# A change to a kernel

A Trainium2 kernel in Tile for eight cores. Each change is traced through the code before it is run; then its result is given, and at the end why.

## The inputs

From the reference program:

~~~python
D_MODEL = 1024
BATCH = 1
SEQ = 1024
DEPTH = 1
GRID_W = 64
CTX_LEN = 256
N_MOD = 6
D_MIX = D_MODEL
D_REC = D_MIX // 2
REC_HEADS = 8
REC_HEAD_DIM = D_REC // REC_HEADS
CONV_W = 4
LRU_C = 8.0
D_POOL = D_MIX // 4
POOL_WINDOWS = (2, 4, 8, 16)
POOL_GROUP = D_POOL // len(POOL_WINDOWS)
D_FOUR = D_MIX - D_REC - D_POOL
FOUR_HEADS = 4
FOUR_HEAD_DIM = D_FOUR // FOUR_HEADS
D_IN = 2 * D_REC + D_POOL + D_FOUR
N_GROUPS = 4
EXPERTS_PER_GROUP = 4
N_EXPERTS = N_GROUPS * EXPERTS_PER_GROUP
TOP_K_EXPERT = 2
D_EXPERT = 512
EPS = 1e-6
kernel_name = 'hybrid_rglru_pool_fourier_hmoe_dit'
~~~

The reference program's inputs, by name, type and shape, before any split over the cores:

~~~text
x: bfloat16 [1, 1024, 1024]
c: bfloat16 [1, 1024]
ctx: bfloat16 [1, 256, 1024]
c_ctx: bfloat16 [1024]
mod_w: bfloat16 [1, 1024, 6144]
mod_b: bfloat16 [1, 6144]
norm_mix_g: bfloat16 [1, 1024]
norm_ffn_g: bfloat16 [1, 1024]
w_in: bfloat16 [1, 1024, 1536]
conv_w: bfloat16 [1, 4, 512]
conv_b: bfloat16 [1, 512]
rec_gate_a_w: bfloat16 [1, 2, 8, 64, 64]
rec_gate_a_b: bfloat16 [1, 2, 512]
rec_gate_x_w: bfloat16 [1, 2, 8, 64, 64]
rec_gate_x_b: bfloat16 [1, 2, 512]
rec_lambda: bfloat16 [1, 2, 512]
pool_w: bfloat16 [1, 4, 64, 64]
pool_scale: bfloat16 [1, 256]
fourier_w: bfloat16 [1, 4, 64, 64]
w_out: bfloat16 [1, 1024, 1024]
router_group_w: bfloat16 [1, 1024, 4]
router_group_b: bfloat16 [1, 4]
router_expert_w: bfloat16 [1, 1024, 16]
router_expert_b: bfloat16 [1, 16]
expert_w_gate: bfloat16 [1, 16, 1024, 512]
expert_w_up: bfloat16 [1, 16, 1024, 512]
expert_w_down: bfloat16 [1, 16, 512, 1024]
final_norm_g: bfloat16 [1024]
~~~

## The kernel

This version passes the check below. Parts that the changes do not touch are left out, as marked.

~~~python
from contextlib import ExitStack
import numpy as np
import concourse.bass as bass
from concourse import mybir
ALL = ("core_a", "core_b", "hbm")
GRP = ("core_a", "core_b")
CAP = 64
def input_shard_spec():
    return {
        "x": (None, ALL, None),
        "ctx": (None, ALL, None),
        "c": (None, ALL),
        "c_ctx": (ALL,),
        "mod_w": (None, ALL, None),
        "conv_w": (None, None, ALL),
        "conv_b": (None, ALL),
        "rec_gate_a_w": (None, None, ALL, None, None),
        "rec_gate_a_b": (None, None, ALL),
        "rec_gate_x_w": (None, None, ALL, None, None),
        "rec_gate_x_b": (None, None, ALL),
        "rec_lambda": (None, None, ALL),
        "pool_w": (None, GRP, None, "hbm"),
        "pool_scale": (None, ALL),
        "fourier_w": (None, GRP, None, "hbm"),
        "expert_w_gate": (None, ALL, None, None),
        "expert_w_up": (None, ALL, None, None),
        "expert_w_down": (None, ALL, None, None),
    }
def _tables():
    p = np.arange(128)[:, None]
    k = np.arange(1024)[None, :]
    th = 2 * np.pi * ((k * p) % 1024) / 1024
    cosm = np.cos(th).reshape(128, 128, 8).transpose(0, 2, 1)
    sinm = np.sin(th).reshape(128, 128, 8).transpose(0, 2, 1)
    trig = np.stack([cosm, sinm], axis=1)
    thi = trig.astype(np.float16)
    trig = np.stack([thi, (trig - thi).astype(np.float16)], axis=1)
    d = np.arange(64)
    ph = 2 * np.pi * ((d[:, None] * d[None, :]) % 64) / 64
    dq = np.zeros((64, 8, 2, 64), np.float32)
    for q in range(8):
        ang = ph + 2 * np.pi * q / 8
        dq[:, q, 0] = np.cos(ang)
        dq[:, q, 1] = -np.sin(ang)
    bm = np.zeros((4, 1024, 1024), np.float32)
    ic = np.zeros((4, 1024), np.float32)
    for g, w in enumerate((2, 4, 8, 16)):
        def band(n):
            t = np.arange(n)
            lo = np.clip(t - w // 2, 0, n)
            hi = np.clip(t + (w - w // 2), 0, n)
            return ((t[:, None] >= lo[None, :]) & (t[:, None] < hi[None, :])).astype(np.float32), hi - lo
        rb, rc = band(16)
        cb, ccn = band(64)
        cnt = (rc[:, None] * ccn[None, :]).reshape(1024).astype(np.float32)
        bm[g] = np.einsum("ab,cd->acbd", rb, cb).reshape(1024, 1024) - np.diag(cnt)
        ic[g] = 1.0 / cnt
    return trig, dq, bm, ic
def kernel(tc, ins, outs):
    nc = tc.nc
    BF, F32, F16 = mybir.dt.bfloat16, mybir.dt.float32, mybir.dt.float16
    A, OP, AX = mybir.ActivationFunctionType, mybir.AluOpType, mybir.AxisListType
    G8 = [list(range(8))]
# ... lines 64 to 72 left out
    t_iota = nc.inline_tensor(
        np.tile(np.arange(CAP, dtype=np.float32), (128, 16)).astype(bfnp), name="t_iota")
    pid = nc.sync.partition_id()
    grp = pid // 2
    mm = nc.tensor.matmul
    V, S, P = nc.vector, nc.scalar, nc.gpsimd
    def act(out, in_, func=A.Copy, **kw):
        return S.activation(out=out, in_=in_, func=func, **kw)
    def exchange(out, in_, **kw):
        with tc.collective(replica_groups=G8, shared_outs=[out], sems=1) as cc:
            (r,) = cc.sems
            inc = cc.remote_dma_broadcast_einops(out, in_, remote_sem=r, **kw)
            cc.wait_inc(r, inc, acquire=[out])
        return cc
    def after(inst, *deps):
        for d in deps:
            if d is not None:
                tc.add_manual_dep(inst.ins, d.ins.name, mybir.DependencyInfo(
                    mybir.DependencyClass.Sync, mybir.DependencyReason.DATA), reason="order")
        return inst
    perm = tc.sbuf_pool(name="perm", bufs=1)
    psum = tc.psum_pool(name="ps", bufs=8)
    with perm as pp, psum as ps:
        def bank(shape=(128, 512), dt=F32, name="bk"):
            return ps.tile(list(shape), dt, name=name, tag="bk")
        idf = pp.tile([128, 128], F32, name="idf")
        idb = pp.tile([128, 128], BF, name="idb")
        onesf = pp.tile([128, 128], F32, name="onesf")
        onesb = pp.tile([128, 128], F16, name="onesb")
        mhalf = pp.tile([128, 16], F32, name="mhalf")
        vec = pp.tile([128, 128], F32, name="vec")
        wo = pp.tile([128, 8, 1024], BF, name="wo")
        wrf = pp.tile([128, 8, 20], F32, name="wrf")
        rbias = pp.tile([128, 20], F32, name="rbias")
        bcg = pp.tile([128, 1024], F32, name="bcg")
        bcr = pp.tile([128, 3, 1024], BF, name="bcr")
        bcv = [bcg[:], bcr[:, 0], bcr[:, 1], bcr[:, 2]]
        fgb = pp.tile([128, 1024], BF, name="fgb")
        xh = pp.tile([128, 1024], BF, name="xh")
        yrecv = pp.tile([128, 8, 2, 128], F16, name="yrecv")
        tri = pp.tile([128, 128], BF, name="tri")
        iota = pp.tile([128, 16, CAP], BF, name="iota")
        with tc.sbuf_pool(name="stA", bufs=1) as pa, ExitStack() as stack:
            mw = pp.tile([128, 6144], BF, name="mw", tag="t3")
            stg = pa.tile([64, 128], BF, name="stg")
            stb = pa.tile([32, 128], BF, name="stb")
            ch = pa.tile([32, 1024], BF, name="ch")
            cT = pa.tile([128, 2], BF, name="cT")
# ... lines 121 to 140 left out
            wi = pa.tile([128, 8, 128], BF, name="wi")
            wi2 = pa.tile([128, 8, 128], BF, name="wi2")
# ... lines 143 to 147 left out
            gab = pa.tile([128, 64], BF, name="gab")
            gxb = pa.tile([128, 64], BF, name="gxb")
            nc.sync.dma_start(out=gab[:], in_=ins["rec_gate_a_w"].rearrange("o d h i j -> (o d h i) j"))
            nc.sync.dma_start(out=gxb[:], in_=ins["rec_gate_x_w"].rearrange("o d h i j -> (o d h i) j"))
            pwf = pa.tile([128, 64], BF, name="pwf")
            nc.sync.dma_start(out=pwf[0:64, 0:32], in_=ins["fourier_w"][0, 0])
            nc.sync.dma_start(out=pwf[64:128, 0:32], in_=ins["pool_w"][0, 0])
            xTt = pp.tile([128, 2, 8, 4, 160], BF, name="xTt", tag="t1")
            xTa = [xTt[:, h] for h in range(2)]
            rcv1 = pa.tile([128, 8, 16, 2], F32, name="rcv1")
            rcv2 = pa.tile([128, 8, 32, 1], F32, name="rcv2")
            rbc = pa.tile([128, 8, 160], F32, name="rbc")
            cc = stack.enter_context(tc.collective(
                replica_groups=G8, shared_outs=[rcv1[:], xTt[:], rbc[:], rcv2[:], yrecv[:]], sems=6))
            slots = list(cc.sems)
            def xchg(out, in_, **kw):
                r = slots.pop(0)
                inc = cc.remote_dma_broadcast_einops(out, in_, remote_sem=r, **kw)
                trig = cc.last_trigger
                cc.wait_inc(r, inc, acquire=[out])
                return trig
            V.memset(onesf[:], 1.0)
            V.memset(onesb[:], 1.0)
            P.memset(mhalf[:], -0.5)
            c32 = pa.tile([128, 2], F32, name="c32")
            sc = pa.tile([128, 8], F32, name="sc")
# ... lines 174 to 176 left out
            cs = pa.tile([128, 2, 2], F16, name="cs")
            V.tensor_scalar(out=cs[:, :, 0], in0=sc[:, 2:4], scalar1=0.5, scalar2=None, op0=OP.mult)
            V.scalar_tensor_tensor(out=cs[:, :, 1], in0=sc[:, 2:4], scalar=0.5, in1=cs[:, :, 0], op0=OP.mult, op1=OP.subtract)
            def mod_part(rcv, ct0, nct, ncv, name):
                pm = bank((128, nct, ncv, 2), F32)
                for ct in range(nct):
                    mm(pm[:, ct], lhsT=mw[:, (ct0 + ct) * 128:(ct0 + ct + 1) * 128], rhs=cs[:, 0:ncv], start=True, stop=True)
                snd = pa.tile([128, nct, ncv], F32, name=name + "s", tag="snd")
                V.tensor_reduce(out=snd[:], in_=pm[:], axis=AX.X, op=OP.add)
                return xchg(rcv[:], snd[:], repeat="R p a c -> S p R a c")
            def mod_sum(rcv, ct0, nct, ncv, name):
                res = pa.tile([128, nct, ncv], F32, name=name)
                V.tensor_reduce(out=res[:], in_=rcv[:].rearrange("p r a c -> p a c r"), axis=AX.X, op=OP.add)
                V.tensor_tensor(out=res[:], in0=res[:],
                                in1=vec[:, ct0:ct0 + nct].unsqueeze(2).broadcast_to([128, nct, ncv]), op=OP.add)
                return res
            mod_part(rcv1, 0, 16, 2, "mod1")
            xl = [pa.tile([128, 4, 160], BF, name="xl%d" % h) for h in range(2)]
# ... lines 195 to 205 left out
            ss = pa.tile([128, 8], F32, name="ss")
            junk = pa.tile([128, 1024], BF, name="junk", tag="jk")
# ... lines 208 to 212 left out
            rdg = pa.tile([128, 160], F32, name="rdg", tag="rw")
# ... lines 214 to 218 left out
            rls = pa.tile([128, 160], F32, name="rls")
            V.tensor_copy(out=rls[:], in_=pr[:])
            trig_r = xchg(rbc[:], rls[:], repeat="R p f -> S p R f")
            chain = [trig_r, trig_r]
            def bulk(out, in_):
                d = after(nc.sync.dma_start(out=out, in_=in_), chain[-2])
                chain.append(d)
                return d
            bulk(mw[:, 2048:4096], ins["mod_w"][0, :, 2048:4096])
            bulk(mw[:, 4096:6144], ins["mod_w"][0, :, 4096:6144])
            dqt = pa.tile([64, 8, 2, 64], F32, name="dqt", tag="dq")
            bulk(dqt[:], t_dq[:, :])
            trg = pa.tile([128, 2, 2, 8, 128], F16, name="trg")
            bulk(trg[:, 0], t_trig[:, 0:2048])
            bulk(trg[:, 1], t_trig[:, 2048:4096])
            gli = pa.tile([128, 1024], F32, name="gli")
            gel, icb = gli[0:64, :], gli
            bulk(icb[64:96, :], t_ic[bass.ds(grp, 1), :].partition_broadcast(32))
            bmt = pa.tile([128, 8, 1024], BF, name="bmt", tag="t2")
# ... lines 238 to 242 left out
            wr = pa.tile([128, 8, 20], BF, name="wr")
            bulk(wr[:, :, 0:4], ins["router_group_w"][0].rearrange("(k p) e -> p k e", p=128))
            bulk(wr[:, :, 4:20], ins["router_expert_w"][0].rearrange("(k p) e -> p k e", p=128))
            rb = pa.tile([128, 20], BF, name="rb")
# ... lines 247 to 251 left out
            wu = pp.tile([128, 2, 8, 512], BF, name="wu")
            for e in range(2):
                for q in range(2):
                    bulk(wu[:, e, q * 4:q * 4 + 4], ins["expert_w_up"][0, e, q * 512:(q + 1) * 512].rearrange("(k p) h -> p k h", p=128))
            tp = bank((128, 64), BF)
            nc.tensor.transpose(tp[:], stg[:], idb[0:64, 0:64])
            V.tensor_copy(out=vec[:, 0:64], in_=tp[:])
# ... lines 259 to 262 left out
            sv = pa.tile([128, 16], F32, name="sv")
# ... lines 264 to 280 left out
            gs = pa.tile([128, 8, 2], F32, name="gs")
            V.scalar_tensor_tensor(out=gs[:], in0=mod1[:, 8:16], scalar=1.0,
                                   in1=vec[:, 48:56].unsqueeze(2).broadcast_to([128, 8, 2]), op0=OP.add, op1=OP.mult)
            whl = pa.tile([128, 2, 8, 128], F16, name="whl", tag="a1")
            whl2 = pa.tile([128, 2, 8, 128], F16, name="whl2", tag="a2")
            whc = pa.tile([128, 2, 8, 64], F16, name="whc", tag="a3")
# ... lines 287 to 291 left out
            sh = pa.tile([128, 8, 2, 2], F16, name="sh")
# ... lines 293 to 296 left out
            pz2 = [bank((128, 4, 128), F32) for _ in range(2)]
            def zmm(pz, mt, n, ks):
                for k in ks:
                    for h in range(2):
                        mm(pz[:], lhsT=(whl, whl2)[mt][:, h, k], rhs=xTa[k // 4][:, n * 4:n * 4 + 4, k % 4, 32:160],
                           start=(k == 0 and h == 0), stop=(k == 7 and h == 1))
            def zc(half):
                for k in range(half * 4, half * 4 + 4):
                    for h in range(2):
                        mm(pzc[:], lhsT=whc[:, h, k], rhs=xTa[half][:, :, k % 4, 0:32], start=(k == 0 and h == 0), stop=(k == 7 and h == 1))
# ... lines 307 to 314 left out
            zb = pa.tile([128, 2, 2], F32, name="zb")
            V.tensor_reduce(out=zb[:], in_=pb[:].rearrange("p m h c -> p m c h"), axis=AX.X, op=OP.add)
            mod_part(rcv2, 16, 32, 1, "mod2")
            wd = pp.tile([128, 2, 4, 1024], BF, name="wd", tag="t3")
# ... lines 319 to 321 left out
            pw32 = pa.tile([128, 32], F32, name="pw32")
            after(V.tensor_copy(out=pw32[:], in_=pwf[:, 0:32]), gs_i)
            Gr = pa.tile([128, 57, 64], F16, name="Gr")
            Gl = pa.tile([64, 57, 64], F16, name="Gl")
# ... lines 326 to 330 left out
            Gf = pa.tile([64, 32], F32, name="Gf")
# ... lines 332 to 339 left out
            wab = pa.tile([128, 2, 128], F32, name="wab")
# ... lines 341 to 344 left out
            nb = pa.tile([128, 2], F32, name="nb")
            zb2 = pa.tile([128, 2], F32, name="zb2")
# ... lines 347 to 349 left out
            zxc = pa.tile([64, 259], F32, name="zxc")
            zx = pa.tile([128, 515], F32, name="zx")
# ... lines 352 to 355 left out
            cb = pa.tile([128, 4], F32, name="cb")
# ... lines 357 to 360 left out
            u = pa.tile([128, 1280], F32, name="u")
            u2 = pa.tile([128, 512], F32, name="u2", tag="jk")
            def r4(ap):
                return ap.rearrange("p (r t) -> p r t", t=128)
            def conv(eng, dst, src, p0, n, bcol):
                np_ = slice(0, p0)
                eng.tensor_scalar(out=dst, in0=src[:, 0:n], scalar1=vec[np_, 66:67],
                                  scalar2=cb[np_, bcol:bcol + 1], op0=OP.mult, op1=OP.add)
                for t in range(1, 4):
                    eng.scalar_tensor_tensor(out=dst, in0=src[:, t:t + n], scalar=vec[np_, 66 + t:67 + t],
                                             in1=dst, op0=OP.mult, op1=OP.add)
# ... lines 372 to 383 left out
            zg = pa.tile([128, 1024], F32, name="zg")
# ... lines 385 to 387 left out
            CH = ((0, 256), (256, 512), (768, 512))
            thr = pa.tile([128, 1280], F32, name="thr", tag="a1")
            thx = pa.tile([128, 1280], F32, name="thx", tag="a2")
            av = pa.tile([128, 1280], F32, name="av", tag="a3")
# ... lines 392 to 404 left out
            zpf = pa.tile([128, 1024], F32, name="zpf")
# ... lines 406 to 414 left out
            ysend = pa.tile([128, 8, 2, 128], F16, name="ysend")
            yf32 = pa.tile([128, 1024], F32, name="yf32")
# ... lines 417 to 424 left out
            zst = pa.tile([128, 1024], F16, name="zst")
# ... lines 426 to 434 left out
            Tsb = pa.tile([128, 2, 8, 2, 32], F16, name="Tsb")
# ... lines 436 to 452 left out
            uw = pa.tile([128, 2, 8, 32], F16, name="uw")
# ... lines 454 to 466 left out
            gs2 = pa.tile([128, 8], F32, name="gs2")
            V.scalar_tensor_tensor(out=gs2[:], in0=mod2[:, 16:24, 0], scalar=1.0, in1=vec[:, 56:64], op0=OP.add, op1=OP.mult)
            m2h = pa.tile([128, 5, 8], F16, name="m2h")
            for vi, colv in enumerate((mod2[:, 0:8, 0], mod2[:, 8:16, 0], gs2[:], mod2[:, 24:32, 0])):
                P.tensor_copy(out=m2h[:, vi], in_=colv)
            P.tensor_tensor(out=m2h[:, 4], in0=mod2[:, 0:8, 0], in1=m2h[:, 0], op=OP.subtract)
            for vi in range(4):
                pv = [bank() for _ in range(2)]
                parts = (0, 4) if vi == 0 else (vi,)
                for k in range(8):
                    for pi, part in enumerate(parts):
                        mm(pv[k // 4][:, (k % 4) * 128:(k % 4 + 1) * 128], lhsT=m2h[:, part, k:k + 1].broadcast_to([128, 128]),
                           rhs=idb[:], start=(pi == 0), stop=(pi == len(parts) - 1))
                for n in range(2):
                    after(act(bcv[vi][:, n * 512:(n + 1) * 512], pv[n][:]), y_last)
            wr32 = pa.tile([128, 8, 20], F32, name="wr32", tag="rw")
            P.tensor_copy(out=wr32[:], in_=wr[:])
# ... lines 484 to 488 left out
            wg = pp.tile([128, 2, 8, 512], BF, name="wg", tag="t1")
            for e in range(2):
                for q in range(2):
                    bulk(wg[:, e, q * 4:q * 4 + 4], ins["expert_w_gate"][0, e, q * 512:(q + 1) * 512].rearrange("(k p) h -> p k h", p=128))
            for e in range(2):
                for q in range(2):
                    bulk(wd[:, e, q * 2:q * 2 + 2], ins["expert_w_down"][0, e, q * 256:(q + 1) * 256].rearrange("(k p) h -> p k h", p=128))
        with tc.sbuf_pool(name="stB", bufs=1) as pb_:
            x2 = pb_.tile([128, 1024], F32, name="x2")
            tmp = pb_.tile([128, 1024], F32, name="tmp")
            x2T = pb_.tile([128, 8, 128], F32, name="x2T")
            st_ = pb_.tile([128, 64], F32, name="st")
            junk2 = pb_.tile([128, 1024], F32, name="junk2")
            for n in range(2):
                sl = slice(n * 512, (n + 1) * 512)
                pm = bank()
                for r in range(8):
                    for h in range(2):
                        mm(pm[:], lhsT=yrecv[:, r, h], rhs=wo[:, r, sl], start=(r == 0 and h == 0), stop=(r == 7 and h == 1))
                V.tensor_tensor(out=tmp[:, sl], in0=pm[:], in1=bcv[0][:, sl], op=OP.mult)
                V.tensor_tensor(out=x2[:, sl], in0=tmp[:, sl], in1=xh[:, sl], op=OP.add)
                act(junk2[:, sl], x2[:, sl], A.Square, accum_out=st_[:, n:n + 1])
                pt = bank((128, 4, 128), F32)
                for k in range(4):
                    nc.tensor.transpose(pt[:, k], x2[:, n * 512 + k * 128:n * 512 + (k + 1) * 128], idf[:])
                act(x2T[:, n * 4:n * 4 + 4], pt[:])
            plg = bank((128, 20), F32)
            for k in range(8):
                mm(plg[:], lhsT=x2T[:, k], rhs=wrf[:, k], start=(k == 0), stop=(k == 7))
            V.tensor_tensor(out=st_[:, 2:3], in0=st_[:, 0:1], in1=st_[:, 1:2], op=OP.add)
            V.tensor_scalar(out=st_[:, 2:3], in0=st_[:, 2:3], scalar1=1.0 / 1024, scalar2=1e-6, op0=OP.mult, op1=OP.add)
            P.tensor_tensor(out=st_[:, 3:4], in0=st_[:, 2:3], in1=mhalf[:, 0:1], op=OP.pow)
            r2 = st_[:, 3:4]
            lg = pb_.tile([128, 20], F32, name="lg")
            V.scalar_tensor_tensor(out=lg[:], in0=plg[:], scalar=r2, in1=rbias[:], op0=OP.mult, op1=OP.add)
            hbf = pb_.tile([128, 1024], BF, name="hbf")
            V.scalar_tensor_tensor(out=junk2[:], in0=x2[:], scalar=r2, in1=bcv[2], op0=OP.mult, op1=OP.mult)
            V.tensor_tensor(out=hbf[:], in0=junk2[:], in1=bcv[1], op=OP.add)
            V.tensor_reduce(out=st_[:, 4:5], in_=lg[:, 0:4], axis=AX.X, op=OP.max)
            V.tensor_scalar(out=st_[:, 5:6], in0=st_[:, 4:5], scalar1=-1.0, scalar2=None, op0=OP.mult)
            eg = pb_.tile([128, 4], F32, name="eg")
            act(eg[:], lg[:, 0:4], A.Exp, bias=st_[:, 5:6], accum_out=st_[:, 6:7])
            V.reciprocal(out=st_[:, 7:8], in_=st_[:, 6:7])
            pen = pb_.tile([128, 4], F32, name="pen")
            V.tensor_scalar(out=pen[:], in0=lg[:, 0:4], scalar1=st_[:, 4:5], scalar2=None, op0=OP.is_lt)
            le = pb_.tile([128, 16], F32, name="le")
# ... lines 535 to 537 left out
            m8 = pb_.tile([128, 8], F32, name="m8")
            V.max(out=m8[:], in_=le[:])
            V.tensor_tensor(out=st_[:, 8:9], in0=m8[:, 0:1], in1=m8[:, 1:2], op=OP.subtract)
            act(st_[:, 9:10], st_[:, 8:9], A.Tanh, scale=0.5)
            V.tensor_scalar(out=st_[:, 10:11], in0=st_[:, 9:10], scalar1=st_[:, 7:8], scalar2=None, op0=OP.mult)
            V.scalar_tensor_tensor(out=st_[:, 11:12], in0=st_[:, 10:11], scalar=-1.0, in1=st_[:, 7:8], op0=OP.mult, op1=OP.add)
            V.tensor_scalar(out=st_[:, 12:13], in0=st_[:, 11:12], scalar1=0.5, scalar2=None, op0=OP.mult)
            sel = pb_.tile([128, 16], BF, name="sel")
            V.tensor_scalar(out=sel[:], in0=le[:], scalar1=m8[:, 1:2], scalar2=None, op0=OP.is_ge)
            gt1 = pb_.tile([128, 16], F32, name="gt1")
            gt2 = pb_.tile([128, 16], F32, name="gt2")
            V.tensor_scalar(out=gt1[:], in0=le[:], scalar1=m8[:, 0:1], scalar2=st_[:, 10:11], op0=OP.is_ge, op1=OP.mult)
            V.scalar_tensor_tensor(out=gt2[:], in0=sel[:], scalar=st_[:, 12:13], in1=gt1[:], op0=OP.mult, op1=OP.add)
            prk = bank((128, 16), F32)
            mm(prk[:], lhsT=tri[:], rhs=sel[:], start=True, stop=True)
            rk = pb_.tile([128, 16], BF, name="rk")
            msel = pb_.tile([128, 16], F32, name="msel")
            V.tensor_scalar(out=msel[:], in0=sel[:], scalar1=-1024.0, scalar2=1024.0, op0=OP.mult, op1=OP.add)
            V.tensor_tensor(out=rk[:], in0=prk[:], in1=msel[:], op=OP.add)
            Sm = pb_.tile([128, 16, CAP], BF, name="Sm")
            V.tensor_tensor(out=Sm[:], in0=iota[:], in1=rk[:].unsqueeze(2).broadcast_to([128, 16, CAP]), op=OP.is_equal)
            SG = pb_.tile([128, 2, 4, 8, 16], BF, name="SG")
            for j in range(2):
                P.tensor_tensor(out=SG[:, j].rearrange("p m r s -> p r m s"),
                                in0=Sm[:, j:16:2, :].rearrange("p r (m s) -> p r m s", s=16),
                                in1=gt2[:, j:16:2].unsqueeze(2).unsqueeze(3).broadcast_to([128, 8, 4, 16]), op=OP.mult)
            hdt = pb_.tile([128, 2, 8, 8, CAP], BF, name="hdt", tag="og")
            hd = [hdt[:, 0], hdt[:, 1]]
            hr = [pb_.tile([128, 8, 8, CAP], BF, name="hr%d" % j) for j in range(2)]
            for j in range(2):
                for d in range(8):
                    ph = bank((128, 8, CAP), F32)
                    mm(ph[:], lhsT=hbf[:, d * 128:(d + 1) * 128], rhs=Sm[:, j:16:2, :], start=True, stop=True)
                    if d % 2 == 0:
                        V.tensor_copy(out=hd[j][:, :, d], in_=ph[:])
                    else:
                        act(hd[j][:, :, d], ph[:])
                exchange(hr[j][:], hd[j], rearrange="R p S k f -> S p R k f")
            SGt = pb_.tile([128, 8, 128], BF, name="SGt")
            ptg = bank((128, 8, 128), BF)
            for j in range(2):
                for m in range(4):
                    nc.tensor.transpose(ptg[:, j * 4 + m], SG[:, j, m].rearrange("p r s -> p (r s)"), idb[:])
            V.tensor_copy(out=SGt[:], in_=ptg[:])
            yl = [pb_.tile([128, 4, 1024], BF, name="yl%d" % j) for j in range(2)]
            yb = [pb_.tile([128, 4, 1024], BF, name="yb%d" % j) for j in range(2)]
            for j in range(2):
                hid = pb_.tile([128, 4, 4, 8, 16], BF, name="hid", bufs=2)
                for t in range(4):
                    pgt = bank((128, 8, CAP), F32)
                    put = bank((128, 8, CAP), F32)
                    for w, dst in ((wg, pgt), (wu, put)):
                        for k in range(8):
                            mm(dst[:], lhsT=w[:, j, k, t * 128:(t + 1) * 128], rhs=hr[j][:, :, k], start=(k == 0), stop=(k == 7))
                    sg = pb_.tile([128, 8, CAP], F32, name="sg", bufs=2)
# ... lines 593 to 595 left out
                for m in range(4):
                    for n in range(2):
                        py = bank()
                        for t in range(4):
                            mm(py[:], lhsT=hid[:, t, m].rearrange("p r s -> p (r s)"), rhs=wd[:, j, t, n * 512:(n + 1) * 512], start=(t == 0), stop=(t == 3))
                        if n == 0:
                            V.tensor_copy(out=yl[j][:, m, 0:512], in_=py[:])
                        else:
                            act(yl[j][:, m, 512:1024], py[:])
                exchange(yb[j][:], yl[j][:], rearrange="R (S p) m f -> S (R p) m f")
            x3 = pb_.tile([128, 1024], F32, name="x3")
            ob = pb_.tile([128, 1024], BF, name="ob")
            for n in range(2):
                sl = slice(n * 512, (n + 1) * 512)
                pc = bank()
                for j in range(2):
                    for m in range(4):
                        mm(pc[:], lhsT=SGt[:, j * 4 + m], rhs=yb[j][:, m, sl], start=(j == 0 and m == 0), stop=(j == 1 and m == 3))
                V.tensor_tensor(out=tmp[:, sl], in0=pc[:], in1=bcv[3][:, sl], op=OP.mult)
                V.tensor_tensor(out=x3[:, sl], in0=tmp[:, sl], in1=x2[:, sl], op=OP.add)
                act(junk2[:, sl], x3[:, sl], A.Square, accum_out=st_[:, 20 + n:21 + n])
            V.tensor_tensor(out=st_[:, 22:23], in0=st_[:, 20:21], in1=st_[:, 21:22], op=OP.add)
            V.tensor_scalar(out=st_[:, 22:23], in0=st_[:, 22:23], scalar1=1.0 / 1024, scalar2=1e-6, op0=OP.mult, op1=OP.add)
            P.tensor_tensor(out=st_[:, 23:24], in0=st_[:, 22:23], in1=mhalf[:, 0:1], op=OP.pow)
            V.scalar_tensor_tensor(out=ob[:], in0=x3[:], scalar=st_[:, 23:24], in1=fgb[:], op0=OP.mult, op1=OP.mult)
            og = pb_.tile([128, 8, 1024], BF, name="og", tag="og")
            exchange(og[:], ob[:], repeat="R p f -> S p R f")
            nc.sync.dma_start(out=outs[0][0].rearrange("(r p) f -> p r f", p=128), in_=og[:])
~~~

## The check

Each version is built for the chip and then run in the instruction-level simulator with its race detector on. The run must end, and the outputs must be finite and agree with the reference within bounds. A version can fail by a data race, a semaphore race, a deadlock, NaN or inf, wrong values, a read of memory that it has not written, or a refusal by the build. The simulator fills memory that was never written with NaN and refuses most reads of bytes that still belong to an earlier tile. Tile gives a tile its slot at its first write; tiles of one tag take their slots in the order in which the code first writes them, while other ready work may be reordered; a deadlock over slots is found when the kernel is built.

## Change 1, to the kernel above

~~~diff
--- before.py
+++ after.py
@@ -22,9 +22,6 @@
         "pool_w": (None, GRP, None, "hbm"),
         "pool_scale": (None, ALL),
         "fourier_w": (None, GRP, None, "hbm"),
-        "expert_w_gate": (None, ALL, None, None),
-        "expert_w_up": (None, ALL, None, None),
-        "expert_w_down": (None, ALL, None, None),
     }
 def _tables():
     p = np.arange(128)[:, None]
@@ -58,7 +55,7 @@
     return trig, dq, bm, ic
 def kernel(tc, ins, outs):
     nc = tc.nc
-    BF, F32, F16 = mybir.dt.bfloat16, mybir.dt.float32, mybir.dt.float16
+    BF, F32, F16, I32 = mybir.dt.bfloat16, mybir.dt.float32, mybir.dt.float16, mybir.dt.int32
     A, OP, AX = mybir.ActivationFunctionType, mybir.AluOpType, mybir.AxisListType
     G8 = [list(range(8))]
     trig_np, dq_np, bm_np, ic_np = _tables()
@@ -104,12 +101,15 @@
         wo = pp.tile([128, 8, 1024], BF, name="wo")
         wrf = pp.tile([128, 8, 20], F32, name="wrf")
         rbias = pp.tile([128, 20], F32, name="rbias")
-        bcg = pp.tile([128, 1024], F32, name="bcg")
-        bcr = pp.tile([128, 3, 1024], BF, name="bcr")
-        bcv = [bcg[:], bcr[:, 0], bcr[:, 1], bcr[:, 2]]
+        bcg = pp.tile([128, 1024], BF, name="bcg")
+        bcr = pp.tile([128, 4, 1024], BF, name="bcr")
+        bcv = [bcg[:], bcr[:, 0], bcr[:, 1], bcr[:, 2], bcr[:, 3]]
         fgb = pp.tile([128, 1024], BF, name="fgb")
         xh = pp.tile([128, 1024], BF, name="xh")
         yrecv = pp.tile([128, 8, 2, 128], F16, name="yrecv")
+        xl = [pp.tile([128, 4, 160], BF, name="xl%d" % h) for h in range(2)]
+        xg = pp.tile([128, 1024], BF, name="xg")
+        g1c = pp.tile([128, 8], F32, name="g1c")
         tri = pp.tile([128, 128], BF, name="tri")
         iota = pp.tile([128, 16, CAP], BF, name="iota")
         with tc.sbuf_pool(name="stA", bufs=1) as pa, ExitStack() as stack:
@@ -191,7 +191,6 @@
                                 in1=vec[:, ct0:ct0 + nct].unsqueeze(2).broadcast_to([128, nct, ncv]), op=OP.add)
                 return res
             mod_part(rcv1, 0, 16, 2, "mod1")
-            xl = [pa.tile([128, 4, 160], BF, name="xl%d" % h) for h in range(2)]
             for h in range(2):
                 tpx = bank((128, 4, 160), BF)
                 for k in range(4):
@@ -252,7 +251,7 @@
             wu = pp.tile([128, 2, 8, 512], BF, name="wu")
             for e in range(2):
                 for q in range(2):
-                    bulk(wu[:, e, q * 4:q * 4 + 4], ins["expert_w_up"][0, e, q * 512:(q + 1) * 512].rearrange("(k p) h -> p k h", p=128))
+                    bulk(wu[:, e, q * 4:q * 4 + 4], ins["expert_w_up"][0, bass.ds(pid + 8 * e, 1), q * 512:(q + 1) * 512].rearrange("o (k p) h -> p (o k) h", p=128))
             tp = bank((128, 64), BF)
             nc.tensor.transpose(tp[:], stg[:], idb[0:64, 0:64])
             V.tensor_copy(out=vec[:, 0:64], in_=tp[:])
@@ -466,19 +465,19 @@
             mod2 = mod_sum(rcv2, 16, 32, 1, "mod2")
             gs2 = pa.tile([128, 8], F32, name="gs2")
             V.scalar_tensor_tensor(out=gs2[:], in0=mod2[:, 16:24, 0], scalar=1.0, in1=vec[:, 56:64], op0=OP.add, op1=OP.mult)
+            V.tensor_copy(out=g1c[:], in_=mod2[:, 0:8, 0])
             m2h = pa.tile([128, 5, 8], F16, name="m2h")
             for vi, colv in enumerate((mod2[:, 0:8, 0], mod2[:, 8:16, 0], gs2[:], mod2[:, 24:32, 0])):
                 P.tensor_copy(out=m2h[:, vi], in_=colv)
-            P.tensor_tensor(out=m2h[:, 4], in0=mod2[:, 0:8, 0], in1=m2h[:, 0], op=OP.subtract)
-            for vi in range(4):
+            P.tensor_tensor(out=m2h[:, 4], in0=mod2[:, 0:8, 0], in1=gs2[:], op=OP.mult)
+            for vi in (2, 4, 1, 0, 3):
                 pv = [bank() for _ in range(2)]
-                parts = (0, 4) if vi == 0 else (vi,)
                 for k in range(8):
-                    for pi, part in enumerate(parts):
-                        mm(pv[k // 4][:, (k % 4) * 128:(k % 4 + 1) * 128], lhsT=m2h[:, part, k:k + 1].broadcast_to([128, 128]),
-                           rhs=idb[:], start=(pi == 0), stop=(pi == len(parts) - 1))
+                    mm(pv[k // 4][:, (k % 4) * 128:(k % 4 + 1) * 128], lhsT=m2h[:, vi, k:k + 1].broadcast_to([128, 128]),
+                       rhs=idb[:], start=True, stop=True)
                 for n in range(2):
                     after(act(bcv[vi][:, n * 512:(n + 1) * 512], pv[n][:]), y_last)
+            P.tensor_tensor(out=xg[:], in0=xh[:], in1=bcv[2], op=OP.mult)
             wr32 = pa.tile([128, 8, 20], F32, name="wr32", tag="rw")
             P.tensor_copy(out=wr32[:], in_=wr[:])
             P.tensor_tensor(out=wrf[:], in0=wr32[:], in1=gs2[:].unsqueeze(2).broadcast_to([128, 8, 20]), op=OP.mult)
@@ -489,46 +488,50 @@
             wg = pp.tile([128, 2, 8, 512], BF, name="wg", tag="t1")
             for e in range(2):
                 for q in range(2):
-                    bulk(wg[:, e, q * 4:q * 4 + 4], ins["expert_w_gate"][0, e, q * 512:(q + 1) * 512].rearrange("(k p) h -> p k h", p=128))
+                    bulk(wg[:, e, q * 4:q * 4 + 4], ins["expert_w_gate"][0, bass.ds(pid + 8 * e, 1), q * 512:(q + 1) * 512].rearrange("o (k p) h -> p (o k) h", p=128))
             for e in range(2):
                 for q in range(2):
-                    bulk(wd[:, e, q * 2:q * 2 + 2], ins["expert_w_down"][0, e, q * 256:(q + 1) * 256].rearrange("(k p) h -> p k h", p=128))
+                    bulk(wd[:, e, q * 2:q * 2 + 2], ins["expert_w_down"][0, bass.ds(pid + 8 * e, 1), q * 256:(q + 1) * 256].rearrange("o (k p) h -> p (o k) h", p=128))
         with tc.sbuf_pool(name="stB", bufs=1) as pb_:
-            x2 = pb_.tile([128, 1024], F32, name="x2")
-            tmp = pb_.tile([128, 1024], F32, name="tmp")
+            hr = [pb_.tile([128, 8, 8, CAP], BF, name="hr%d" % j) for j in range(2)]
+            yb = [pb_.tile([128, 4, 1024], BF, name="yb%d" % j) for j in range(2)]
+            crv = pb_.tile([128, 8, 4], F32, name="crv")
             x2T = pb_.tile([128, 8, 128], F32, name="x2T")
-            st_ = pb_.tile([128, 64], F32, name="st")
-            junk2 = pb_.tile([128, 1024], F32, name="junk2")
+            sqT = pb_.tile([128, 8, 128], F32, name="sqT")
+            st_ = pb_.tile([128, 32], F32, name="st")
+            plg = bank((128, 20), F32)
+            pss = bank((128, 1), F32)
+            for n in range(2):
+                pm = bank((128, 4, 128), F32)
+                for k in range(4):
+                    d = n * 4 + k
+                    for r in range(8):
+                        for h in range(2):
+                            mm(pm[:, k], lhsT=wo[:, r, d * 128:(d + 1) * 128], rhs=yrecv[:, r, h], start=(r == 0 and h == 0), stop=(r == 7 and h == 1))
+                    V.scalar_tensor_tensor(out=x2T[:, d], in0=pm[:, k], scalar=g1c[:, d:d + 1], in1=xl[n][:, k, 32:160], op0=OP.mult, op1=OP.add)
+                    act(sqT[:, d], x2T[:, d], A.Square)
+            for d in range(8):
+                mm(pss[:], lhsT=sqT[:, d], rhs=onesf[:, 0:1], start=(d == 0), stop=(d == 7))
+            for d in range(8):
+                mm(plg[:], lhsT=x2T[:, d], rhs=wrf[:, d], start=(d == 0), stop=(d == 7))
+            V.tensor_scalar(out=st_[:, 2:3], in0=pss[:], scalar1=1.0 / 1024, scalar2=1e-6, op0=OP.mult, op1=OP.add)
+            P.tensor_tensor(out=st_[:, 3:4], in0=st_[:, 2:3], in1=mhalf[:, 0:1], op=OP.pow)
+            r2 = st_[:, 3:4]
+            mixs = pb_.tile([128, 1024], F32, name="mixs")
+            hbf = pb_.tile([128, 1024], BF, name="hbf")
+            th = pb_.tile([128, 1024], F32, name="th")
             for n in range(2):
                 sl = slice(n * 512, (n + 1) * 512)
                 pm = bank()
                 for r in range(8):
-                    for h in range(2):
-                        mm(pm[:], lhsT=yrecv[:, r, h], rhs=wo[:, r, sl], start=(r == 0 and h == 0), stop=(r == 7 and h == 1))
-                V.tensor_tensor(out=tmp[:, sl], in0=pm[:], in1=bcv[0][:, sl], op=OP.mult)
-                V.tensor_tensor(out=x2[:, sl], in0=tmp[:, sl], in1=xh[:, sl], op=OP.add)
-                act(junk2[:, sl], x2[:, sl], A.Square, accum_out=st_[:, n:n + 1])
-                pt = bank((128, 4, 128), F32)
-                for k in range(4):
-                    nc.tensor.transpose(pt[:, k], x2[:, n * 512 + k * 128:n * 512 + (k + 1) * 128], idf[:])
-                act(x2T[:, n * 4:n * 4 + 4], pt[:])
-            plg = bank((128, 20), F32)
-            for k in range(8):
-                mm(plg[:], lhsT=x2T[:, k], rhs=wrf[:, k], start=(k == 0), stop=(k == 7))
-            V.tensor_tensor(out=st_[:, 2:3], in0=st_[:, 0:1], in1=st_[:, 1:2], op=OP.add)
-            V.tensor_scalar(out=st_[:, 2:3], in0=st_[:, 2:3], scalar1=1.0 / 1024, scalar2=1e-6, op0=OP.mult, op1=OP.add)
-            P.tensor_tensor(out=st_[:, 3:4], in0=st_[:, 2:3], in1=mhalf[:, 0:1], op=OP.pow)
-            r2 = st_[:, 3:4]
+                    mm(pm[:], lhsT=yrecv[:, r, 0], rhs=wo[:, r, sl], start=(r == 0), stop=(r == 7))
+                act(mixs[:, sl], pm[:])
+                V.tensor_tensor(out=th[:, sl], in0=pm[:], in1=bcv[4][:, sl], op=OP.mult)
+                V.tensor_tensor(out=th[:, sl], in0=th[:, sl], in1=xg[:, sl], op=OP.add)
+                V.scalar_tensor_tensor(out=hbf[:, sl], in0=th[:, sl], scalar=r2, in1=bcv[1][:, sl], op0=OP.mult, op1=OP.add)
             lg = pb_.tile([128, 20], F32, name="lg")
             V.scalar_tensor_tensor(out=lg[:], in0=plg[:], scalar=r2, in1=rbias[:], op0=OP.mult, op1=OP.add)
-            hbf = pb_.tile([128, 1024], BF, name="hbf")
-            V.scalar_tensor_tensor(out=junk2[:], in0=x2[:], scalar=r2, in1=bcv[2], op0=OP.mult, op1=OP.mult)
-            V.tensor_tensor(out=hbf[:], in0=junk2[:], in1=bcv[1], op=OP.add)
             V.tensor_reduce(out=st_[:, 4:5], in_=lg[:, 0:4], axis=AX.X, op=OP.max)
-            V.tensor_scalar(out=st_[:, 5:6], in0=st_[:, 4:5], scalar1=-1.0, scalar2=None, op0=OP.mult)
-            eg = pb_.tile([128, 4], F32, name="eg")
-            act(eg[:], lg[:, 0:4], A.Exp, bias=st_[:, 5:6], accum_out=st_[:, 6:7])
-            V.reciprocal(out=st_[:, 7:8], in_=st_[:, 6:7])
             pen = pb_.tile([128, 4], F32, name="pen")
             V.tensor_scalar(out=pen[:], in0=lg[:, 0:4], scalar1=st_[:, 4:5], scalar2=None, op0=OP.is_lt)
             le = pb_.tile([128, 16], F32, name="le")
@@ -537,58 +540,100 @@
                                    in1=lg[:, 4:20].rearrange("p (g e) -> p g e", g=4), op0=OP.mult, op1=OP.add)
             m8 = pb_.tile([128, 8], F32, name="m8")
             V.max(out=m8[:], in_=le[:])
-            V.tensor_tensor(out=st_[:, 8:9], in0=m8[:, 0:1], in1=m8[:, 1:2], op=OP.subtract)
-            act(st_[:, 9:10], st_[:, 8:9], A.Tanh, scale=0.5)
-            V.tensor_scalar(out=st_[:, 10:11], in0=st_[:, 9:10], scalar1=st_[:, 7:8], scalar2=None, op0=OP.mult)
-            V.scalar_tensor_tensor(out=st_[:, 11:12], in0=st_[:, 10:11], scalar=-1.0, in1=st_[:, 7:8], op0=OP.mult, op1=OP.add)
-            V.tensor_scalar(out=st_[:, 12:13], in0=st_[:, 11:12], scalar1=0.5, scalar2=None, op0=OP.mult)
             sel = pb_.tile([128, 16], BF, name="sel")
             V.tensor_scalar(out=sel[:], in0=le[:], scalar1=m8[:, 1:2], scalar2=None, op0=OP.is_ge)
-            gt1 = pb_.tile([128, 16], F32, name="gt1")
-            gt2 = pb_.tile([128, 16], F32, name="gt2")
-            V.tensor_scalar(out=gt1[:], in0=le[:], scalar1=m8[:, 0:1], scalar2=st_[:, 10:11], op0=OP.is_ge, op1=OP.mult)
-            V.scalar_tensor_tensor(out=gt2[:], in0=sel[:], scalar=st_[:, 12:13], in1=gt1[:], op0=OP.mult, op1=OP.add)
-            prk = bank((128, 16), F32)
-            mm(prk[:], lhsT=tri[:], rhs=sel[:], start=True, stop=True)
+            prk = bank((128, 2, 16), F32)
+            mm(prk[:, 0], lhsT=tri[:], rhs=sel[:], start=True, stop=True)
+            mm(prk[:, 1], lhsT=onesb[:], rhs=sel[:], start=True, stop=True)
             rk = pb_.tile([128, 16], BF, name="rk")
             msel = pb_.tile([128, 16], F32, name="msel")
             V.tensor_scalar(out=msel[:], in0=sel[:], scalar1=-1024.0, scalar2=1024.0, op0=OP.mult, op1=OP.add)
-            V.tensor_tensor(out=rk[:], in0=prk[:], in1=msel[:], op=OP.add)
+            V.tensor_tensor(out=rk[:], in0=prk[:, 0], in1=msel[:], op=OP.add)
             Sm = pb_.tile([128, 16, CAP], BF, name="Sm")
-            V.tensor_tensor(out=Sm[:], in0=iota[:], in1=rk[:].unsqueeze(2).broadcast_to([128, 16, CAP]), op=OP.is_equal)
             SG = pb_.tile([128, 2, 4, 8, 16], BF, name="SG")
+            SGt = pb_.tile([128, 8, 128], BF, name="SGt")
+            gt2 = pb_.tile([128, 16], F32, name="gt2")
+            def onehot(j):
+                V.tensor_tensor(out=Sm[:, j * 8:j * 8 + 8], in0=iota[:, j * 8:j * 8 + 8],
+                                in1=rk[:, j * 8:j * 8 + 8].unsqueeze(2).broadcast_to([128, 8, CAP]), op=OP.is_equal)
             for j in range(2):
-                P.tensor_tensor(out=SG[:, j].rearrange("p m r s -> p r m s"),
-                                in0=Sm[:, j:16:2, :].rearrange("p r (m s) -> p r m s", s=16),
-                                in1=gt2[:, j:16:2].unsqueeze(2).unsqueeze(3).broadcast_to([128, 8, 4, 16]), op=OP.mult)
-            hdt = pb_.tile([128, 2, 8, 8, CAP], BF, name="hdt", tag="og")
-            hd = [hdt[:, 0], hdt[:, 1]]
-            hr = [pb_.tile([128, 8, 8, CAP], BF, name="hr%d" % j) for j in range(2)]
-            for j in range(2):
+                onehot(j)
+            cpk = pb_.tile([128, 8, 4], F32, name="cpk")
+            P.memset(cpk[:], 0.0)
+            V.tensor_copy(out=cpk[:, :, 0:2], in_=prk[:, 1].rearrange("p (j s) -> p s j", j=2))
+            V.tensor_reduce(out=st_[:, 5:6], in_=prk[:, 1], axis=AX.X, op=OP.max)
+            V.tensor_copy(out=cpk[:, :, 2:3], in_=st_[:, 5:6].unsqueeze(1).broadcast_to([128, 8, 1]))
+            V.tensor_scalar(out=st_[:, 6:7], in0=st_[:, 4:5], scalar1=-1.0, scalar2=None, op0=OP.mult)
+            eg = pb_.tile([128, 4], F32, name="eg")
+            act(eg[:], lg[:, 0:4], A.Exp, bias=st_[:, 6:7], accum_out=st_[:, 7:8])
+            V.reciprocal(out=st_[:, 8:9], in_=st_[:, 7:8])
+            V.tensor_tensor(out=st_[:, 9:10], in0=m8[:, 0:1], in1=m8[:, 1:2], op=OP.subtract)
+            act(st_[:, 10:11], st_[:, 9:10], A.Tanh, scale=0.5)
+            V.tensor_scalar(out=st_[:, 11:12], in0=st_[:, 10:11], scalar1=st_[:, 8:9], scalar2=None, op0=OP.mult)
+            V.scalar_tensor_tensor(out=st_[:, 12:13], in0=st_[:, 11:12], scalar=-1.0, in1=st_[:, 8:9], op0=OP.mult, op1=OP.add)
+            V.tensor_scalar(out=st_[:, 13:14], in0=st_[:, 12:13], scalar1=0.5, scalar2=None, op0=OP.mult)
+            gt1 = pb_.tile([128, 16], F32, name="gt1")
+            V.tensor_scalar(out=gt1[:], in0=le[:], scalar1=m8[:, 0:1], scalar2=st_[:, 11:12], op0=OP.is_ge, op1=OP.mult)
+            V.scalar_tensor_tensor(out=gt2[:], in0=sel[:], scalar=st_[:, 13:14], in1=gt1[:], op0=OP.mult, op1=OP.add)
+            hdt = pb_.tile([128, 2, 8, 8, CAP], BF, name="hdt")
+            yl = [pb_.tile([128, 4, 1024], BF, name="yl%d" % j) for j in range(2)]
+            x2 = pb_.tile([128, 1024], F32, name="x2")
+            x3 = pb_.tile([128, 1024], F32, name="x3")
+            ci = pb_.tile([1, 16], I32, name="ci")
+            PE = mybir.EngineType.PE
+            def dispatch(j):
                 for d in range(8):
                     ph = bank((128, 8, CAP), F32)
-                    mm(ph[:], lhsT=hbf[:, d * 128:(d + 1) * 128], rhs=Sm[:, j:16:2, :], start=True, stop=True)
+                    mm(ph[:], lhsT=hbf[:, d * 128:(d + 1) * 128], rhs=Sm[:, j * 8:j * 8 + 8], start=True, stop=True)
                     if d % 2 == 0:
-                        V.tensor_copy(out=hd[j][:, :, d], in_=ph[:])
+                        V.tensor_copy(out=hdt[:, j, :, d], in_=ph[:])
                     else:
-                        act(hd[j][:, :, d], ph[:])
-                exchange(hr[j][:], hd[j], rearrange="R p S k f -> S p R k f")
-            SGt = pb_.tile([128, 8, 128], BF, name="SGt")
-            ptg = bank((128, 8, 128), BF)
-            for j in range(2):
-                for m in range(4):
-                    nc.tensor.transpose(ptg[:, j * 4 + m], SG[:, j, m].rearrange("p r s -> p (r s)"), idb[:])
-            V.tensor_copy(out=SGt[:], in_=ptg[:])
-            yl = [pb_.tile([128, 4, 1024], BF, name="yl%d" % j) for j in range(2)]
-            yb = [pb_.tile([128, 4, 1024], BF, name="yb%d" % j) for j in range(2)]
-            for j in range(2):
+                        act(hdt[:, j, :, d], ph[:])
+            def weights_t():
+                for j in range(2):
+                    P.tensor_tensor(out=SG[:, j].rearrange("p m r s -> p r m s"),
+                                    in0=Sm[:, j * 8:j * 8 + 8, :].rearrange("p r (m s) -> p r m s", s=16),
+                                    in1=gt2[:, j * 8:j * 8 + 8].unsqueeze(2).unsqueeze(3).broadcast_to([128, 8, 4, 16]), op=OP.mult)
+                ptg = bank((128, 8, 128), BF)
+                for j in range(2):
+                    for m in range(4):
+                        nc.tensor.transpose(ptg[:, j * 4 + m], SG[:, j, m].rearrange("p r s -> p (r s)"), idb[:])
+                act(SGt[:], ptg[:])
+            def sized():
+                cr = pb_.tile([1, 4], F32, name="cr")
+                V.tensor_reduce(out=cr[:], in_=crv[0:1].rearrange("p r c -> p c r"), axis=AX.X, op=OP.max)
+                cw = pb_.tile([1, 16], F32, name="cw")
+                V.memset(cw[:], 0.0)
+                V.tensor_scalar(out=cw[:, 0:2], in0=cr[:, 0:2], scalar1=1.0, scalar2=float(CAP), op0=OP.max, op1=OP.min)
+                for m in range(1, 4):
+                    V.tensor_scalar(out=cw[:, 2 * m:2 * m + 2], in0=cr[:, 0:2], scalar1=float(16 * m), scalar2=511.0, op0=OP.is_gt, op1=OP.mult)
+                V.tensor_scalar(out=cw[:, 2:8], in0=cw[:, 2:8], scalar1=1.0, scalar2=None, op0=OP.add)
+                V.tensor_copy(out=cw[:, 8:9], in_=cr[:, 2:3])
+                V.tensor_copy(out=ci[:], in_=cw[:])
+                out = []
+                for j in range(2):
+                    n = nc.values_load(ci[0:1, j:j + 1], engines=[PE], min_val=1, max_val=CAP)
+                    ra, rb_ = nc.tensor.shape_register(8 * j), nc.tensor.shape_register(8 * j + 1)
+                    i0 = nc.tensor.move_shape([ra, rb_], [[(1, n), (8 * CAP, 8), (1, 1), (1, 1)], [(1, n), (CAP, 8), (1, 1), (1, 1)]])
+                    ws = [nc.values_load(ci[0:1, 2 * m + j:2 * m + j + 1], engines=[PE], min_val=1, max_val=512) for m in range(1, 4)]
+                    rw = [nc.tensor.shape_register(8 * j + 2 + m) for m in range(3)]
+                    i1 = nc.tensor.move_shape(rw, [[(1, w), (1, 1), (1, 1), (1, 1)] for w in ws])
+                    out.append((ra, rb_, rw, i0, i1))
+                return out
+            def expert(j, regs):
                 hid = pb_.tile([128, 4, 4, 8, 16], BF, name="hid", bufs=2)
                 for t in range(4):
                     pgt = bank((128, 8, CAP), F32)
                     put = bank((128, 8, CAP), F32)
                     for w, dst in ((wg, pgt), (wu, put)):
                         for k in range(8):
-                            mm(dst[:], lhsT=w[:, j, k, t * 128:(t + 1) * 128], rhs=hr[j][:, :, k], start=(k == 0), stop=(k == 7))
+                            o_, r_ = dst[:], hr[j][:, :, k]
+                            if regs is not None and k > 0:
+                                i = mm(o_.shape_from_register(regs[1]), lhsT=w[:, j, k, t * 128:(t + 1) * 128],
+                                       rhs=r_.shape_from_register(regs[0]), start=False, stop=(k == 7))
+                                after(i, regs[3])
+                            else:
+                                mm(o_, lhsT=w[:, j, k, t * 128:(t + 1) * 128], rhs=r_, start=(k == 0), stop=(k == 7))
                     sg = pb_.tile([128, 8, CAP], F32, name="sg", bufs=2)
                     act(sg[:], pgt[:], A.Silu)
                     V.tensor_tensor(out=hid[:, t].rearrange("p m r s -> p r m s"), in0=sg[:].rearrange("p r (m s) -> p r m s", s=16),
@@ -597,27 +642,69 @@
                     for n in range(2):
                         py = bank()
                         for t in range(4):
-                            mm(py[:], lhsT=hid[:, t, m].rearrange("p r s -> p (r s)"), rhs=wd[:, j, t, n * 512:(n + 1) * 512], start=(t == 0), stop=(t == 3))
+                            o_, r_ = py[:], wd[:, j, t, n * 512:(n + 1) * 512]
+                            if regs is not None and m > 0:
+                                i = mm(o_.shape_from_register(regs[2][m - 1]), lhsT=hid[:, t, m].rearrange("p r s -> p (r s)"),
+                                       rhs=r_.shape_from_register(regs[2][m - 1]), start=(t == 0), stop=(t == 3))
+                                after(i, regs[4])
+                            else:
+                                mm(o_, lhsT=hid[:, t, m].rearrange("p r s -> p (r s)"), rhs=r_, start=(t == 0), stop=(t == 3))
                         if n == 0:
                             V.tensor_copy(out=yl[j][:, m, 0:512], in_=py[:])
                         else:
                             act(yl[j][:, m, 512:1024], py[:])
-                exchange(yb[j][:], yl[j][:], rearrange="R (S p) m f -> S (R p) m f")
-            x3 = pb_.tile([128, 1024], F32, name="x3")
+            def combine(prev):
+                for n in range(2):
+                    sl = slice(n * 512, (n + 1) * 512)
+                    pc = bank()
+                    for j in range(2):
+                        for m in range(4):
+                            mm(pc[:], lhsT=SGt[:, j * 4 + m], rhs=yb[j][:, m, sl], start=(j == 0 and m == 0), stop=(j == 1 and m == 3))
+                    V.tensor_tensor(out=th[:, sl], in0=pc[:], in1=bcv[3][:, sl], op=OP.mult)
+                    V.tensor_tensor(out=x3[:, sl], in0=th[:, sl], in1=prev[:, sl], op=OP.add)
             ob = pb_.tile([128, 1024], BF, name="ob")
-            for n in range(2):
-                sl = slice(n * 512, (n + 1) * 512)
-                pc = bank()
+            og = wo
+            def finish():
+                for n in range(2):
+                    sl = slice(n * 512, (n + 1) * 512)
+                    act(mixs[:, sl], x3[:, sl], A.Square, accum_out=st_[:, 20 + n:21 + n])
+                V.tensor_tensor(out=st_[:, 22:23], in0=st_[:, 20:21], in1=st_[:, 21:22], op=OP.add)
+                V.tensor_scalar(out=st_[:, 22:23], in0=st_[:, 22:23], scalar1=1.0 / 1024, scalar2=1e-6, op0=OP.mult, op1=OP.add)
+                P.tensor_tensor(out=st_[:, 23:24], in0=st_[:, 22:23], in1=mhalf[:, 0:1], op=OP.pow)
+                V.scalar_tensor_tensor(out=ob[:], in0=x3[:], scalar=st_[:, 23:24], in1=fgb[:], op0=OP.mult, op1=OP.mult)
+                exchange(og[:], ob[:], repeat="R p f -> S p R f")
+                nc.sync.dma_start(out=outs[0][0].rearrange("(r p) f -> p r f", p=128), in_=og[:])
+            with tc.collective(replica_groups=G8, shared_outs=[crv[:], hr[0][:], hr[1][:], yb[0][:], yb[1][:]], sems=5) as cb_:
+                sm = list(cb_.sems)
+                def xb(out, in_, pat):
+                    r = sm.pop(0)
+                    inc = cb_.remote_dma_broadcast_einops(out, in_, remote_sem=r, rearrange=pat)
+                    cb_.wait_inc(r, inc, acquire=[out])
+                xb(crv[:], cpk[:], "R p S f -> S p R f")
                 for j in range(2):
-                    for m in range(4):
-                        mm(pc[:], lhsT=SGt[:, j * 4 + m], rhs=yb[j][:, m, sl], start=(j == 0 and m == 0), stop=(j == 1 and m == 3))
-                V.tensor_tensor(out=tmp[:, sl], in0=pc[:], in1=bcv[3][:, sl], op=OP.mult)
-                V.tensor_tensor(out=x3[:, sl], in0=tmp[:, sl], in1=x2[:, sl], op=OP.add)
-                act(junk2[:, sl], x3[:, sl], A.Square, accum_out=st_[:, 20 + n:21 + n])
-            V.tensor_tensor(out=st_[:, 22:23], in0=st_[:, 20:21], in1=st_[:, 21:22], op=OP.add)
-            V.tensor_scalar(out=st_[:, 22:23], in0=st_[:, 22:23], scalar1=1.0 / 1024, scalar2=1e-6, op0=OP.mult, op1=OP.add)
-            P.tensor_tensor(out=st_[:, 23:24], in0=st_[:, 22:23], in1=mhalf[:, 0:1], op=OP.pow)
-            V.scalar_tensor_tensor(out=ob[:], in0=x3[:], scalar=st_[:, 23:24], in1=fgb[:], op0=OP.mult, op1=OP.mult)
-            og = pb_.tile([128, 8, 1024], BF, name="og", tag="og")
-            exchange(og[:], ob[:], repeat="R p f -> S p R f")
-            nc.sync.dma_start(out=outs[0][0].rearrange("(r p) f -> p r f", p=128), in_=og[:])
+                    dispatch(j)
+                    xb(hr[j][:], hdt[:, j], "R p S k f -> S p R k f")
+                weights_t()
+                regs = sized()
+                for n in range(2):
+                    sl = slice(n * 512, (n + 1) * 512)
+                    P.tensor_tensor(out=x2[:, sl], in0=mixs[:, sl], in1=bcv[0][:, sl], op=OP.mult)
+                    P.tensor_tensor(out=x2[:, sl], in0=x2[:, sl], in1=xh[:, sl], op=OP.add)
+                for j in range(2):
+                    expert(j, regs[j])
+                    xb(yb[j][:], yl[j][:], "R (S p) m f -> S (R p) m f")
+            combine(x2)
+            finish()
+            over = nc.values_load(ci[0:1, 8:9], min_val=0, max_val=128)
+            with tc.If(over > CAP):
+                V.tensor_scalar(out=rk[:], in0=rk[:], scalar1=float(-CAP), scalar2=None, op0=OP.add)
+                for j in range(2):
+                    onehot(j)
+                    dispatch(j)
+                    exchange(hr[j][:], hdt[:, j], rearrange="R p S k f -> S p R k f")
+                weights_t()
+                for j in range(2):
+                    expert(j, None)
+                    exchange(yb[j][:], yl[j][:], rearrange="R (S p) m f -> S (R p) m f")
+                combine(x3)
+                finish()
~~~

### Trace

1. The diff, in order.
 - Spec: the three expert weights are no longer sharded. `I32` is added.
 - Perm: `bcg` becomes BF, `bcr` gets 4 rows, `bcv` gets 5 entries. `xl` moves to perm; `xg` and `g1c` are new.
 - `wu`, `wg` and `wd` loads select expert `pid + 8 * e`.
 - `m2h[:, 4]` becomes gate × `gs2`; rows are broadcast in order 2, 4, 1, 0, 3.
 - stB: a transposed router path (`x2T`, `sqT`, `pss`, `plg`), a token path (`mixs`, `th`, `hbf`), counts (`prk[:, 1]`, `cpk`, `crv`), one collective with 5 semaphores, register-shaped matmuls, `og = wo`, and an overflow pass in `tc.If`.

2. Do the unsharded weights and the one-hot agree? `bass.ds(pid + 8 * e, 1)` gives core S experts S and S+8, from axis 1 of 16. "o (k p) h -> p (o k) h" on [1,512,512] gives [128,4,512], the shape of `wu[:, e, q*4:q*4+4]`. Dispatch uses `Sm[:, j * 8:j * 8 + 8]`, so destination S receives expert 8j+S. `gt2[:, j * 8:j * 8 + 8]` uses the same order.

3. Does the algebra hold? `bcv[2]` is `gs2`, `bcv[4]` is gate × `gs2`, `bcv[1]` is the shift. `th` = mix·gate·gs2 + x·gs2 with `xg` = `xh`·`bcv[2]`, and `hbf` = `th`·r2 + shift, which is the old formula. `xg` follows `bcv[2]` in the code and uses only SBUF, as GpSimd requires. The token path takes only the fp16 high half `yrecv[:, r, 0]`; the router keeps both halves with fp32 `g1c`, so selection stays accurate. The filling of `xl` is left out. The moved declaration still precedes the loop printed directly after its old place, and `xl` now outlives stA.

4. PSUM groups in `pm[:, k]`: four groups share a bank, each finished (16 matmuls) before the next start. A start clears bits but not data, so the finished columns keep their sums. The two groups in `prk` close likewise. `onesb` (F16) with `sel` (BF) mixes two 16-bit types, as `yrecv` with `wo` does; 0 and 1 are exact in both.

5. Space is close, in bytes per partition with 32-byte padding, from printed tiles.
 - Perm: small tiles through `vec` 2112, `wo` 16384, `wrf` 640, `rbias` 96, `bcg` 2048, `bcr` 8192, `fgb` and `xh` 4096, `yrecv` 4096, `xl` 2560, `xg` 2048, `g1c` 32, `tri` 256, `iota` 2048, t3 16384, t1 20480, `wu` 16384: 97856.
 - stB: `hr`, `yb`, `hdt`, `yl` 65536; six fp32 rows (`x2T`, `sqT`, `mixs`, `th`, `x2`, `x3`) 24576; `hbf`, `Sm`, `SG`, `SGt`, `ob` 10240; `hid` 8192; `sg` 4096; small tiles 1056: 113696.
 - Total 211552 against about 208 KiB. Printed stA tiles give about 112.7 thousand, total about 210.5 thousand. Both fit, on the printed lines.

6. Semaphores: `xb` pops once for `crv`, twice for `hr`, twice for `yb`: 5 of `sems=5`. Each has its own increment and wait. `og = wo` is a shared output written after the mixing matmuls that read `wo`; Tile tracks that tile.

7. Could cores disagree on `over`? `cpk[:, :, 2:3]` sends the core's largest count to all S, and `cr` takes the maximum over R. Every core obtains the same value, so the branch is uniform. Ranks 64 to 127 become 0 to 63 after `-CAP`; unselected entries stay near 960 and match no iota.

8. First register shape, the gate and up matmuls. `k == 0` writes `dst[:]`, all 512 columns. For k = 1 to 7 the input shape is (1,n),(512,8) and the output (1,n),(64,8), matching `hr[j][:, :, k]` and `dst`. With n = 20, columns 20 to 63 of each source keep the k = 0 product, which is zero because those one-hot columns are empty. Every column that `act(sg[:], pgt[:], A.Silu)` reads was written by this tile. Closed.

9. Second register shape, the down matmuls: does `py` get the same cover? For m = 0 the full 512 columns are written. For m = 1 to 3 every t, t = 0 with `start=(t == 0)` included, uses `o_.shape_from_register(regs[2][m - 1])`. The width comes from `is_gt` 16m, times 511, plus 1: 512 if the count exceeds 16m, else 1. There is no full-width first matmul here.

10. Which width runs? A core has 128 tokens with two choices among 16 experts, 16 per expert on average. The count is the maximum over 8 sources, perhaps in the twenties. Then m = 1 has w = 512, while m = 2 (32) and m = 3 (48) have w = 1. Exact counts depend on the inputs, but w = 512 at m = 3 for every expert on every core would need each expert above 48 tokens from some source.

11. Who reads `py` then? `V.tensor_copy(out=yl[j][:, m, 0:512], in_=py[:])` for n = 0 and `act(yl[j][:, m, 512:1024], py[:])` for n = 1 read all 512 columns. With w = 1 the four matmuls write column 0 only. `py = bank()` is a fresh tile on one of 8 slots of tag `bk`; columns 1 to 511 hold what the previous tile left, for example a `pgt` or `put` of the same expert call, whose eight allocations just wrote every slot.

12. Is the stale value harmless? Numerically yes: old gate or up sums are finite, and the `SGt` rows for empty slots are zero, so `combine` adds zero. PSUM clears only bits, not data, as the Trainium skill's PSUM page states, so on silicon those columns simply hold old sums. The check, however, refuses most reads of bytes that still belong to an earlier tile, and no printed line writes columns 1 to 511 in this tile.

13. Remaining places: the overflow `expert(j, None)` uses full shapes. `hid` with `bufs=2` and `sg` rotate as before. `after(i, regs[3])` and `after(i, regs[4])` order each matmul behind its shape registers; indices 8j to 8j+4 are distinct for the two j.

14. Weighing: routing, algebra, semaphores and space close on the printed lines. The fault met first is the full-width read of `py` at m = 2 or 3 after one-column writes. It holds on any schedule when a count is at most 48. What remains uncertain is whether the simulator's ownership follows the register's run-time shape; if it credits the whole operand, the values would still come out right. The forecast is a refused read of another tile's data.

Verdict before the run: it reads memory that it has not written, or goes out of bounds (chance of passing: 36 in 100).

### Result

The version read memory that it had not written, or went out of bounds.

~~~text
concourse.bass_interp.WorkerFailure: Worker process crashed during simulation: 1 (exit code 1), 2 (exit code 1), 3 (exit code 1), 4 (exit code 1), 5 (exit code 1), 6 (exit code 1), 7 (exit code 1)
Worker 1 raised RuntimeError: Attempt to read data for psum tensor bk_1408 (id: 75) accessed memory that's potentially conflicting with
- bk_1342 (line 94, id: 67)
(The other workers' errors are in this exception's `raised`, and on stderr.)
~~~

## Trying a fix

Steps 9 to 12 of the trace found this fault. `bk_1408` fits `py` at `m = 2`, `n = 0`, and `bk_1342` fits `pgt` at `t = 2`: ids 75 and 67 are eight allocations apart, one turn of the eight slots. A repair must write all 512 columns before the copy; a full first matmul does.

~~~diff
--- before.py
+++ after.py
@@ -644,5 +644,5 @@
                         for t in range(4):
                             o_, r_ = py[:], wd[:, j, t, n * 512:(n + 1) * 512]
-                            if regs is not None and m > 0:
+                            if regs is not None and m > 0 and t > 0:
                                 i = mm(o_.shape_from_register(regs[2][m - 1]), lhsT=hid[:, t, m].rearrange("p r s -> p (r s)"),
                                        rhs=r_.shape_from_register(regs[2][m - 1]), start=(t == 0), stop=(t == 3))
~~~

The `t == 0` matmul now starts the group over all 512 columns; narrow ones add to it. Where the width is 1, every slot of that block is empty, so `hid` is zero there and the columns hold zero. The gate and up matmuls already use this form with `k == 0`, and that code came before the stop. No space or semaphore count changes. The main risk lies in later code not yet run, the tail and the `tc.If` arm. Chance of passing: 76 in 100.

The patched version passed the check.

The run confirms the one-line patch under this check; the patched version was not run on a chip. It cures the fault: every column the copies read is now written by this tile's own `t == 0` matmul. It gives up the narrow width on that one matmul of four in each block with `m > 0`; the other three keep the register's width. The gate and up matmuls already start at full width, and no order was added. Writing all 512 columns was one repair, not the only one, as "must" had it: a memset of the tile before the matmuls writes them too, and a copy as narrow as the matmuls reads no others, provided that the rest of `yl` is written another way before it is sent.

## Why change 1 failed

A copy may read only the columns that have been written in its own tile, at whatever width the register holds in the run. The check's section states this rule: most reads of bytes that still belong to an earlier tile are refused. Before the change, all four matmuls into `py` had the full 512-column shape, so the `start=True` one covered everything that the copies read.

On a chip, the Trainium skill's PSUM page has a start clear bits and leave data, so the copy would take finite old sums, which zero `SGt` rows multiply in `combine`. By the code, only the check objects there; this was not run.

The trace in hindsight. The forecast was right, by the right cause. Steps 9 to 11 decided it: width 1, no full-width first matmul, full-width read. Step 12 tied the stale columns to the check's ownership rule.

Step 11's example fits the message. Each `expert` call allocates 8 `pgt` and `put` tiles before its `py` tiles. If slots are taken in turn, the four `py` tiles of m = 0 and 1 fall on the slots of t = 0 and 1, and those of m = 2 and 3 on the slots of t = 2 and 3.

Step 14's doubt, whether the simulator credits the whole operand, is settled: it does not. Step 10's counts were estimates; the failure bears out that a narrow width ran. Step 3 left the filling of `xl` to unprinted lines, and step 5's stA total rested on printed tiles; the patched version keeps both and passes.

To carry over. When matmuls into a rotating PSUM tile take their output width from a register, check that every column that the evacuating copy reads has been written in that tile at every value that the register can take. A full-width first matmul with `start=True` is one way to do it.
